# Transformer block: latent attention, gated recurrence, Fourier mixing, gated MLP

A Trainium2 kernel in Tile, and a series of changes to it. Each change is traced through the code, then its result is given.

A setup stage turns the conditioning vectors into modulation rows and gains. A first main stage then walks the 256-token context block and four 512-token blocks: `prep` normalises and transposes a block into high and low float32r halves, and `token_major` and `feature_major` multiply them with streamed weights by three matmuls per product. `hgrn`, `attention_in`, `values_in` and `fourier_in` consume the PSUM accumulators and leave intermediate results in DRAM tiles. Later stages do the Fourier sums, the attention with its softmax, the output projection and the gated MLP. Tile creates all semaphores from tile accesses, so what can stall the kernel is the number of slots per tag and the order in which a tag's tiles are first written.

## The inputs

The reference program's inputs, by name, type and shape:

~~~text
x: float32 [1, 2048, 1024]
c: float32 [1, 1024]
ctx: float32 [1, 256, 1024]
c_ctx: float32 [1024]
w_mod: float32 [1, 1024, 6144]
b_mod: float32 [1, 6144]
norm1_g: float32 [1, 1024]
norm2_g: float32 [1, 1024]
w_in: float32 [1, 1024, 2752]
q_norm_g: float32 [1, 256]
w_uq: float32 [1, 256, 768]
kv_norm_g: float32 [1, 128]
w_ukv: float32 [1, 128, 1024]
lb_param: float32 [1, 2, 512]
hg_norm_g: float32 [1, 256]
w_fourier: float32 [1, 256, 256]
w_out: float32 [1, 1024, 1024]
w_gate_up: float32 [1, 1024, 5632]
w_down: float32 [1, 2816, 1024]
final_norm_g: float32 [1024]
~~~

## The kernel

This version passes the check below. Parts that the changes do not touch are left out, as marked.

~~~python
import math
from contextlib import ExitStack
import numpy as np
import concourse.bass as bass
import concourse.tile as tile
from concourse import mybir
from concourse._compat import with_exitstack
F32 = mybir.dt.float32
F32R = mybir.dt.float32r
U8 = mybir.dt.uint8
AF = mybir.ActivationFunctionType
ALU = mybir.AluOpType
AX = mybir.AxisListType
PSUM = bass.MemoryType.PSUM
DRAM = bass.MemoryType.DRAM
P = 128
D = 1024
KT = D // P
SEQ = 2048
CTX = 256
NTOK = SEQ + CTX
TB = 512
NB = SEQ // TB
EPS = 1e-6
HID = 2816
HT = HID // P
NKEY = NTOK // P
C_CKV, C_KR, C_HQ, C_HFF, C_HFB, C_HI, C_HG, C_FN = 256, 384, 448, 960, 1472, 1984, 2240, 2496
V_C, V_CC, V_N1, V_N2, V_BM, V_LB, V_QG, V_ROWS = 0, 8, 16, 24, 32, 80, 88, 90
def strided(t, offset, dims):
    a = t[:]
    return bass.AP(tensor=a.tensor, offset=a.offset + offset, ap=[list(a.ap[0])] + [list(d) for d in dims])
# ... lines 33 to 38 left out
):
    nc = tc.nc
    pe, act, dve, pool, sp = nc.tensor, nc.scalar, nc.vector, nc.gpsimd, nc.sync
    dram = ctx.enter_context(tc.tile_pool(name="dram", bufs=1, space=DRAM))
    const = ctx.enter_context(tc.tile_pool(name="const", bufs=1))
    mlap = [dram.tile([CTX if b == NB else TB, 512], F32, name=f"mlap{b}") for b in range(NB + 1)]
    wts = dram.tile([P, 4096], F32, name="wts")
    dsbs = [dram.tile([4, P, 4, 64], F32, name=f"dsbs{b}") for b in range(NB + 1)]
    uva = dram.tile([NB - 1, TB, 512], F32, name="uva")
    uvz = dram.tile([TB, 512], F32, name="uvz")
    gates = [dram.tile([TB, 256], F32, name=f"gates{b}") for b in range(NB)]
    qbs = [dram.tile([4, P, TB], F32, name=f"qbs{b}") for b in range(NB)]
    os_ = [dram.tile([TB, 256], F32, name=f"os{b}") for b in range(NB)]
    mixt = [dram.tile([D, TB], F32, name=f"mixt{b}") for b in range(NB)]
    def hi(eng, dst, src):
        if eng is pool:
            pool.tensor_scalar(dst, src, 1.0, 0.0, ALU.mult, ALU.add)
        elif eng is act:
            act.copy(dst, src)
        else:
            dve.tensor_copy(dst, src)
    def lo(dst, src, h, eng=None):
        (eng or dve).tensor_tensor(dst, src, h, ALU.subtract)
    def mm3(ps, ah, al, bh, bl, first, last):
        pe.matmul(ps, ah, bl, start=first, stop=False)
        pe.matmul(ps, ah, bh, start=False, stop=False)
        pe.matmul(ps, al, bh, start=False, stop=last)
    ident = const.tile([P, P], F32, name="ident")
    sp.dma_start(ident, k_ident)
    half = const.tile([P, 16], F32, name="half")
    dve.memset(half, -0.5)
    vecs = const.tile([P, V_ROWS], F32, name="vecs")
    modt = const.tile([P, 2, 16], F32, name="modt")
    mod2t = const.tile([P, 16], F32, name="mod2t")
    gain1 = const.tile([P, 2, 8], F32, name="gain1")
    gain2 = const.tile([P, 8], F32, name="gain2")
    lbt = const.tile([P, 8], F32, name="lbt")
    omlb = const.tile([P, 8], F32, name="omlb")
    csil = const.tile([P, 16], F32, name="csil")
    qg = const.tile([P, 2], F32, name="qg")
    fbs = const.tile([P, 4, NKEY], F32, name="fbs")
    ones = const.tile([P, P], F32, name="ones")
    dve.memset(ones, 1.0)
    def rstd(rp, ssq, n, scale, name):
        m = rp.tile([P, 16], F32, tag="rs_m", name=name + "m")
        r = rp.tile([P, 16], F32, tag="rs_r", name=name + "r")
        pool.tensor_scalar(m[:, :n], ssq, scale, EPS, ALU.mult, ALU.add)
        pool.tensor_tensor(r[:, :n], m[:, :n], half[:, :n], ALU.pow)
        return r
    with ExitStack() as ph:
        pad = ph.enter_context(tc.tile_pool(name="p0pad", bufs=1))
        pad.tile([P, 112 * 256], F32, name="pad0")
        pl = ph.enter_context(tc.tile_pool(name="p0", bufs=1, reuse_waits="tile"))
        wpl = ph.enter_context(tc.tile_pool(name="p0w", bufs=3, reuse_waits="tile"))
        ps0 = ph.enter_context(tc.tile_pool(name="p0ps", bufs=1, reuse_waits="tile", space=PSUM))
        rows = pl.tile([V_ROWS, P], F32, name="rows")
        for r0, n, src in (
            (V_C, 8, c.rearrange("o (k p) -> (o k) p", p=P)),
            (V_CC, 8, c_ctx.rearrange("(k p) -> k p", p=P)),
            (V_N1, 8, norm1_g.rearrange("o (k p) -> (o k) p", p=P)),
            (V_N2, 8, norm2_g.rearrange("o (k p) -> (o k) p", p=P)),
            (V_BM, 48, b_mod.rearrange("o (k p) -> (o k) p", p=P)),
            (V_LB, 8, lb_param.rearrange("o d (k p) -> (o d k) p", p=P)),
            (V_QG, 2, q_norm_g.rearrange("o (k p) -> (o k) p", p=P)),
        ):
            sp.dma_start(rows[r0:r0 + n, :], src)
        pst = ps0.tile([P, V_ROWS], F32, name="pst")
        pe.transpose(pst, rows, ident[:V_ROWS, :V_ROWS])
        dve.tensor_copy(vecs, pst)
        act.activation(csil, vecs[:, V_C:V_C + 16], AF.Silu)
        lbv = vecs[:, V_LB:V_LB + 8]
        le = pl.tile([P, 8], F32, name="le")
        ls = pl.tile([P, 8], F32, name="ls")
# ... lines 112 to 117 left out
        pm = [ps0.tile([2, 512], F32, name=f"pm{n}") for n in range(4)]
        cv = csil.rearrange("p (w k) -> p k w", w=2)
        for kt in range(KT):
            wt = wpl.tile([P, 2048], F32, name="wt")
            sp.dma_start(wt, w_mod[0, kt * P:(kt + 1) * P, 0:2048])
            for n in range(4):
                pe.matmul(pm[n], cv[:, kt, :], wt[:, n * 512:(n + 1) * 512], start=kt == 0, stop=kt == KT - 1)
        mrow = pl.tile([2, 2048], F32, name="mrow")
        for n in range(4):
            (act.copy if n % 2 else dve.tensor_copy)(mrow[:, n * 512:(n + 1) * 512], pm[n])
        pmt = ps0.tile([P, 16, 2], F32, name="pmt")
# ... lines 129 to 133 left out
    with ExitStack() as ph:
        b4 = ph.enter_context(tc.tile_pool(name="p1b4", bufs=4, reuse_waits="tile"))
        e2 = ph.enter_context(tc.tile_pool(name="p1e2", bufs=2, reuse_waits="tile"))
        ea = ph.enter_context(tc.tile_pool(name="p1ea", bufs=1, reuse_waits="tile"))
        wp = ph.enter_context(tc.tile_pool(name="p1w", bufs=2, reuse_waits="tile"))
        xmp = ph.enter_context(tc.tile_pool(name="p1xm", bufs=9, reuse_waits="tile"))
        odd = ph.enter_context(tc.tile_pool(name="p1odd", bufs=1, reuse_waits="tile"))
        cp = ph.enter_context(tc.tile_pool(name="p1c", bufs=1, reuse_waits="tile"))
        b1 = ph.enter_context(tc.tile_pool(name="p1b1", bufs=1, reuse_waits="tile"))
        b2 = ph.enter_context(tc.tile_pool(name="p1b2", bufs=2, reuse_waits="tile"))
        e1 = ph.enter_context(tc.tile_pool(name="p1e1", bufs=1, reuse_waits="tile"))
        eb = ph.enter_context(tc.tile_pool(name="p1eb", bufs=1, reuse_waits="tile"))
        hp = [ph.enter_context(tc.tile_pool(name="p1even", bufs=1, reuse_waits="tile")), odd]
        pss = ph.enter_context(tc.tile_pool(name="p1pss", bufs=2, reuse_waits="tile", space=PSUM))
        psm = ph.enter_context(tc.tile_pool(name="p1psm", bufs=4, reuse_waits="tile", space=PSUM))
        ps1 = ph.enter_context(tc.tile_pool(name="p1ps1", bufs=1, reuse_waits="tile", space=PSUM))
        masks = cp.tile([P, 5, TB], U8, name="masks")
        maskf = b1.tile([P, 5, P], F32, tag="kt", name="maskf")
# ... lines 152 to 154 left out
        kvg = eb.tile([P, 128], F32, name="kvg")
        sp.dma_start(kvg, kv_norm_g[0:1, :].to_broadcast([P, 128]))
        cwh = e1.tile([P, 2, 512], F32R, name="cwh")
        cwl = e1.tile([P, 2, 512], F32R, name="cwl")
        bd = e1.tile([P, 2, P], F32, tag="zh", name="bd")
        sp.dma_start(bd, k_dft64.rearrange("s p q -> p s q"))
        wf = e1.tile([P, 2, 256], F32, tag="zl", name="wf")
        sp.dma_start(wf, w_fourier[0].rearrange("(k p) n -> p k n", p=P))
        for k in range(2):
            pcw = psm.tile([P, 512], F32, tag="mm", name="pcw")
# ... lines 165 to 169 left out
        for h in range(4):
            state[h] = b2.tile([P, 64], F32, tag=f"S{h}", bufs=6, name=f"S{h}_i")
            dve.memset(state[h], 0.0)
        blocks = [(ctx_in[0], 1, 0, CTX, NB)] + [(x[0], 0, b * TB, TB, b) for b in range(NB)]
        def load_w(cols, n, k0, nk, eng):
            raw = wp.tile([P, 1536], F32, tag="wraw", bufs=3, name="wraw")
            wh = wp.tile([P, 1536], F32R, tag="wh", name="wh")
            wl = wp.tile([P, 1536], F32R, tag="wl", name="wl")
# ... lines 178 to 187 left out
        def pieces(n):
            step = min(4, 1536 // n)
            return [(k0, min(step, KT - k0)) for k0 in range(0, KT, step)]
        def prep(blk):
            src, w, t0, T, bi = blk
            nt = T // P
            xs = []
            ssq = e2.tile([P, 4], F32, tag="ssq", name="ssq")
            for t in range(nt):
                xt = b4.tile([P, D], F32, tag="xt", name="xt")
                sp.dma_start(xt, src[t0 + t * P:t0 + (t + 1) * P, :])
                junk = ea.tile([P, D], mybir.dt.bfloat16, tag="junk", name="junk")
                act.activation(junk, xt, AF.Square, accum_out=ssq[:, t:t + 1])
                xs.append(xt)
            r = rstd(e2, ssq[:, :nt], nt, 1.0 / D, "rx")
            for t in range(nt):
                dve.tensor_scalar(xs[t], xs[t], r[:, t:t + 1], None, ALU.mult)
            xh, xl = [], []
            for k in range(KT):
                pt = ps1.tile([P, TB], F32, tag="tp", name="ptx")
                for t in range(nt):
                    pe.transpose(pt[:, t * P:(t + 1) * P], xs[t][:, k * P:(k + 1) * P], ident)
                xm = e2.tile([P, TB], F32, tag="xmt", name="xmt")
                act.activation(xm[:, :T], pt[:, :T], AF.Identity, bias=modt[:, w, k:k + 1], scale=gain1[:, w, k:k + 1])
                if w == 0:
                    h = xmp.tile([P, TB], F32R, tag="xh", name="xh")
                    l = xmp.tile([P, TB], F32R, tag="xl", name="xl")
                else:
                    if k % 4 == 0:
                        ch = e1.tile([P, 1024], F32R, tag=("zh", "zl")[k // 4], name="xch")
                    if k % 2 == 0 and k < 4:
                        cl = e1.tile([P, 512], F32R, tag="uv", bufs=2, name="xcl")
                    if k == 4:
                        cl = ea.tile([P, 1024], F32R, tag="pt", name="xcl2")
                    h = ch[:, k % 4 * CTX:(k % 4 + 1) * CTX]
                    l = cl[:, k % 2 * CTX:(k % 2 + 1) * CTX] if k < 4 else cl[:, (k - 4) * CTX:(k - 3) * CTX]
                hi(pool, h[:, :T], xm[:, :T])
                lo(l[:, :T], xm[:, :T], h[:, :T])
                xh.append(h)
                xl.append(l)
            return xh, xl
        def token_major(xm, blk, cols):
            T = blk[3]
            n = sum(wd for _, wd in cols)
            acc = [psm.tile([P, 512], F32, tag="mm", name="acc") for _ in range(T // P)]
            for k0, nk in pieces(n):
                wh, wl = load_w(cols, n, k0, nk, pool if T == TB else act)
                for k in range(nk):
                    kk = k0 + k
                    for t in range(T // P):
                        ts = slice(t * P, (t + 1) * P)
                        mm3(acc[t][:, :n], xm[0][kk][:, ts], xm[1][kk][:, ts], wh[:, k, :], wl[:, k, :],
                            kk == 0, kk == KT - 1)
            return acc
        def feature_major(xm, blk, cols):
            T = blk[3]
            n = sum(wd for _, wd in cols)
            acc = [psm.tile([P, TB], F32, tag="mm", name="accf") for _ in range(n // P)]
            for k0, nk in pieces(n):
                wh, wl = load_w(cols, n, k0, nk, pool if T == TB else act)
                for k in range(nk):
                    kk = k0 + k
                    for f in range(n // P):
                        fs = slice(f * P, (f + 1) * P)
                        mm3(acc[f][:, :T], wh[:, k, fs], wl[:, k, fs], xm[0][kk][:, :T], xm[1][kk][:, :T],
                            kk == 0, kk == KT - 1)
            return acc
        def hgrn(blk, h, acc, vt):
            lat = blk[1] == 0
            T = blk[3]
            nch = T // P
            bi = blk[4]
            ch0 = 4 * bi
            hs = slice(h * 64, (h + 1) * 64)
            if lat:
                pq, pff, pfb = acc
            else:
                pff, pfb = acc
            if lat:
                f3 = hp[h % 2].tile([P, 3, T], F32, tag="f3", name="f3")
                k2 = hp[h % 2].tile([P, 2, T], F32, tag="k2", name="k2")
            else:
                f3 = ea.tile([P, 2, T], F32, tag="rope", name="f3c")
                k2 = ea.tile([P, 2, T], F32, tag="junk", name="k2c")
            act.activation(f3[:, 0, :], pff[:, :T], AF.Sigmoid)
            act.activation(f3[:, 1, :], pfb[:, :T], AF.Sigmoid)
            for d in range(2):
                i = d * 4 + h
                pool.tensor_scalar(f3[:, d, :], f3[:, d, :], omlb[:, i:i + 1], lbt[:, i:i + 1], ALU.mult, ALU.add)
            pool.tensor_scalar(k2, f3[:, 0:2, :], -1.0, 1.0, ALU.mult, ALU.add)
            if lat:
                pool.tensor_scalar(f3[:, 2, :], f3[:, 0, :], 1.0, 0.0, ALU.mult, ALU.add)
                q = hp[h % 2].tile([P, T], F32, tag="q", name="q")
                act.activation(q, pq[:, :T], AF.Sigmoid)
                dve.tensor_tensor(q, pq[:, :T], q, ALU.mult)
                q2 = hp[h % 2].tile([P, 2, T], F32, tag="q2", name="q2")
                dve.tensor_tensor(q2, f3[:, 1:3, :], strided(q, 0, [[0, 2], [1, T]]), ALU.mult)
                kd = b1.tile([P, T], F32, tag="kd", name="kd")
                dve.tensor_tensor(kd, k2[:, 0, :], k2[:, 1, :], ALU.add)
                pr = b1.tile([P, TB], F32, tag="pr", name="pr")
            tt = f3
            ns = 3 if lat else 2
            m = 1
            while m < P:
                npair = T // (2 * m)
                nb = T // m
                if lat and m <= 16:
                    ku = b2.tile([P, T], F32, tag="ku", name="ku")
                    act.copy(strided(ku, 0, [[2 * m, npair], [m, 2], [1, m]]),
                             strided(k2, 0, [[2 * m, npair], [T + m, 2], [1, m]]))
                    psl = pss.tile([P, TB], F32, tag="hs", name="psl")
# ... lines 299 to 306 left out
                elif lat:
                    if m == 32:
                        pf = pss.tile([P, TB], F32, tag="hs", name="pfin")
# ... lines 310 to 325 left out
                nt_ = b1.tile([P, 3, npair], F32, tag=f"tt{m}", name=f"tt{m}")
# ... lines 327 to 331 left out
            kt = b1.tile([P, 2, 4, P], F32, tag="kt", name="kt")
            for d in range(2):
                pk = ps1.tile([P, TB], F32, tag="tp", name="pk")
# ... lines 335 to 337 left out
            pd = ps1.tile([P, 2, 4, 64], F32, tag="ho", name="pd")
# ... lines 339 to 341 left out
            dsb = b2.tile([P, 4, 64], F32, tag="dsb", name="dsb")
# ... lines 343 to 345 left out
            for cc in range(nch):
                sts.append(state[h])
                sn = b2.tile([P, 64], F32, tag=f"S{h}", bufs=6, name=f"S{h}")
                dve.scalar_tensor_tensor(sn, state[h], tt[:, 0, cc:cc + 1], pd[:, 0, cc, :], ALU.mult, ALU.add)
                state[h] = sn
            if lat:
                dve.copy_predicated(pr, masks[:, 4, :], pf)
                act.dma_start(qbs[bi][h], q2[:, 0, :])
                po = ps1.tile([P, 2, 4, 64], F32, tag="ho", name="po")
# ... lines 355 to 358 left out
                ot = b2.tile([P, 4, 64], F32, tag="ot", name="ot")
                act.copy(ot, po[:, 0, :, :])
                act.dma_start(os_[bi][:, hs].rearrange("(c p) n -> p c n", p=P), ot)
        def fourier_in(xm, blk):
            acc = feature_major(xm, blk, [(C_FN, 256)])
            zh = e1.tile([P, 2, TB], F32R, tag="zh", name="zh")
            zl = e1.tile([P, 2, TB], F32R, tag="zl", name="zl")
            for f in range(2):
                hi(act, zh[:, f, :], acc[f])
                lo(zl[:, f, :], acc[f], zh[:, f, :])
            for t in range(4):
                ts = slice(t * P, (t + 1) * P)
                pu = psm.tile([P, 512], F32, tag="mm", name="pu")
                for f in range(2):
                    mm3(pu, zh[:, f, ts], zl[:, f, ts], cwh[:, f, :], cwl[:, f, :], f == 0, f == 1)
                uv = e1.tile([P, 512], F32, tag="uv", bufs=2, name="uv")
                act.copy(uv, pu)
                sp.dma_start((uva[blk[4]] if blk[4] < NB - 1 else uvz)[t * P:(t + 1) * P, :], uv)
        def attention_in(xm, blk):
            _, w, t0, T, bi = blk
            lat = w == 0
            nt = T // P
            c0 = 0 if lat else C_CKV
            acc = token_major(xm, blk, [(c0, 448 - c0)])
            pt = ea.tile([P, 4, 448], F32, tag="pt", name="pt")
            sq = e2.tile([P, 2, 4], F32, tag="sq", name="sq")
            for t in range(nt):
                act.copy(pt[:, t, c0:448], acc[t][:, :448 - c0])
                junk = ea.tile([P, D], mybir.dt.bfloat16, tag="junk", name="junk2")
                if lat:
                    act.activation(junk[:, :256], pt[:, t, 0:256], AF.Square, accum_out=sq[:, 0, t:t + 1])
                act.activation(junk[:, 256:384], pt[:, t, 256:384], AF.Square, accum_out=sq[:, 1, t:t + 1])
            rq = rstd(e2, sq[:, 0, :], 4, 1.0 / 256, "rq") if lat else None
            rk = rstd(e2, sq[:, 1, :nt], nt, 1.0 / 128, "rk")
            for t in range(nt):
                if lat:
                    dve.tensor_scalar(pt[:, t, 0:256], pt[:, t, 0:256], rq[:, t:t + 1], None, ALU.mult)
                dve.scalar_tensor_tensor(pt[:, t, 256:384], pt[:, t, 256:384], rk[:, t:t + 1], kvg, ALU.mult, ALU.mult)
            if lat:
                rope = ea.tile([P, 2, 4, 64], F32, tag="rope", name="rope")
                for s in range(2):
                    sp.dma_start(rope[:, s], k_rope[s, t0:t0 + TB, :].rearrange("(c p) n -> p c n", p=P))
                ra = eb.tile([P, 4, 64], F32, tag="ra", name="ra")
                rb = eb.tile([P, 4, 64], F32, tag="rb", name="rb")
                kr = pt[:, :, 384:448]
                dve.tensor_tensor(ra, kr, rope[:, 0], ALU.mult)
                krv = kr.rearrange("p c (a s n) -> p c a s n", a=2, s=2)
                rbv = rb.rearrange("p c (a s n) -> p c a s n", a=2, s=2)
                snv = rope[:, 1].rearrange("p c (a s n) -> p c a s n", a=2, s=2)
                for s in range(2):
                    dve.tensor_tensor(rbv[:, :, :, s, :], krv[:, :, :, 1 - s, :], snv[:, :, :, s, :], ALU.mult)
                dve.tensor_tensor(kr, ra, rb, ALU.add)
            sp.dma_start(mlap[bi][:, c0:448].rearrange("(c p) n -> p c n", p=P), pt[:, :nt, c0:448])
            sp.dma_start(mlap[bi][:, 448:512].rearrange("(c p) n -> p c n", p=P), pt[:, :nt, 384:448])
        def attention_weights():
            dve.tensor_scalar(qg, vecs[:, V_QG:V_QG + 2], 1.0 / math.sqrt(192.0), None, ALU.mult)
            uq = ea.tile([P, 2, 4, 192], F32, tag="pt", name="uq")
            sp.dma_start(uq, w_uq[0].rearrange("(k p) (h n) -> p k h n", p=P, h=4))
            ukv = e1.tile([P, 4, 2, P], F32, tag="zh", name="ukv")
            sp.dma_start(ukv, w_ukv[0].rearrange("p (h s n) -> p h s n", h=4, s=2))
            def parts(src, shape, o):
                h = e1.tile([P, 512], F32R, tag="uv", bufs=2, name="wph")
                hv = h.rearrange("p (a h n) -> p a h n", a=shape[0], h=shape[1])
                hi(act, hv, src)
                sp.dma_start(wts[:, o:o + 512], h.bitcast(F32))
                l = e1.tile([P, 512], F32R, tag="uv", bufs=2, name="wpl")
                lv = l.rearrange("p (a h n) -> p a h n", a=shape[0], h=shape[1])
                for a in range(shape[0]):
                    lo(lv[:, a], src[:, a], hv[:, a])
                sp.dma_start(wts[:, o + 512:o + 1024], l.bitcast(F32))
            parts(uq[:, :, :, 128:192], (2, 4), 2048)
            parts(strided(ukv, P, [[0, 1], [2 * P, 4], [1, P]]), (1, 4), 3072)
            wabv = wts[:].rearrange("p (x n) -> p x n", n=P)
            for h in range(4):
                pt = pss.tile([P, 512], F32, tag="hs", name="ptw")
                pe.transpose(pt[:, 0:P], ukv[:, h, 0, :], ident)
                for k in range(2):
                    pe.transpose(pt[:, P * (k + 1):P * (k + 2)], uq[:, k, h, 0:128], ident)
                wt = ea.tile([P, 3, P], F32, tag="rope", name="wtt")
                dve.tensor_copy(wt, pt[:, 0:384].rearrange("p (a b) -> p a b", a=3))
                pw = pss.tile([P, 512], F32, tag="hs", name="ptw2")
                for k in range(2):
                    pe.matmul(pw[:, k * P:(k + 1) * P], wt[:, k + 1, :], wt[:, 0, :], start=True, stop=True)
                pwv = pw[:, 0:256].rearrange("p (k n) -> p k n", k=2)
                wh = eb.tile([P, 2, P], F32R, tag="ra", name="wah")
                wl = eb.tile([P, 2, P], F32R, tag="rb", name="wal")
                hi(act, wh, pwv)
                lo(wl, pwv, wh)
                for k in range(2):
                    sp.dma_start(wabv[:, k * 4 + h, :], wh[:, k, :].bitcast(F32))
                    sp.dma_start(wabv[:, 8 + k * 4 + h, :], wl[:, k, :].bitcast(F32))
        def values_in(xm, blk, vp):
            _, w, t0, T, bi = blk
            nt = T // P
            acc = token_major(xm, blk, [(C_HI, 512 if w == 0 else 256)])
            vt = vp.tile([P, 4, 256], F32, tag="vt", name="vt")
            for t in range(nt):
                dve.tensor_copy(vt[:, t, :], acc[t][:, 0:256])
                if w == 0:
                    gt = hp[0].tile([P, 256], F32, tag="gt", bufs=2, name="gt")
                    act.activation(gt, acc[t][:, 256:512], AF.Sigmoid)
                    dve.tensor_tensor(gt, acc[t][:, 256:512], gt, ALU.mult)
                    sp.dma_start(gates[bi][t * P:(t + 1) * P, :], gt)
            return vt
        def head(xm, blk, h, vt):
            cols = [(C_HFF + h * P, P), (C_HFB + h * P, P)]
            if blk[1] == 0:
                cols = [(C_HQ + h * P, P)] + cols
            hgrn(blk, h, feature_major(xm, blk, cols), vt)
        xc = prep(blocks[0])
        vc = values_in(xc, blocks[0], hp[1])
        xm = prep(blocks[1])
        for n, blk in enumerate(blocks[1:]):
            vt = values_in(xm, blk, hp[n % 2])
            end = n + 1 == NB
            if end:
                attention_in(xm, blk)
            for h in range(4):
                if h == 2 and n == 1:
                    attention_weights()
                if n == 0:
                    head(xc, blocks[0], h, vc)
                    if h == 3:
                        attention_in(xc, blocks[0])
                if h == 3 and not end:
                    nxm = prep(blocks[n + 2])
                head(xm, blk, h, vt)
            if not end:
                attention_in(xm, blk)
            fourier_in(xm, blk)
            if not end:
                xm = nxm
    gpool = ctx.enter_context(tc.tile_pool(name="gpool", bufs=1, side="right", reuse_waits="tile"))
    g1b = gpool.tile([P, D], F32, name="g1b")
    g2b = gpool.tile([P, D], F32, name="g2b")
    tail = ctx.enter_context(ExitStack())
    tailps = ctx.enter_context(ExitStack())
    with ExitStack() as ph:
        vp = tail.enter_context(tc.tile_pool(name="p3v", bufs=1, side="right", reuse_waits="tile"))
        qp1 = ph.enter_context(tc.tile_pool(name="p3q1", bufs=1, reuse_waits="tile"))
        qp2 = ph.enter_context(tc.tile_pool(name="p3q2", bufs=2, reuse_waits="tile"))
        cp = ph.enter_context(tc.tile_pool(name="p3c", bufs=1, reuse_waits="tile"))
        psp = tailps.enter_context(tc.tile_pool(name="p3psp", bufs=2, reuse_waits="tile", space=PSUM))
        pso = tailps.enter_context(tc.tile_pool(name="p3pso", bufs=1, reuse_waits="tile", space=PSUM))
        wvh = vp.tile([P, 4, P], F32R, name="wvh")
        wvl = vp.tile([P, 4, P], F32R, name="wvl")
        ckh = vp.tile([P, NKEY, P], F32R, name="ckh")
        ckl = vp.tile([P, NKEY, P], F32R, name="ckl")
        wpeh = cp.tile([P, 2, 256], F32R, name="wpeh")
        wpel = cp.tile([P, 2, 256], F32R, name="wpel")
        wabh = cp.tile([P, 2, 4, P], F32R, name="wabh")
        wabl = cp.tile([P, 2, 4, P], F32R, name="wabl")
        kth = cp.tile([P, NTOK], F32R, name="kth")
        ktl = cp.tile([P, NTOK], F32R, name="ktl")
        kp = cp.tile([P, NTOK], F32R, name="kp")
        def keys(g):
            kv = qp2.tile([P, 2, 256], F32, tag=f"q{g // 2 % 4}", name="kv")
# ... lines 516 to 518 left out
            pt = ps1.tile([P, 512], F32, tag=f"p{'ab'[g // 2 % 2]}{g // 4 % 2}", name="ptk")
# ... lines 520 to 527 left out
        def queries(b):
            t0 = b * TB
            qp = qp1.tile([P, 4, 4, 2, 64], F32, tag="qp", name="qp")
            cq = qp1.tile([P, 4, 256], F32, tag="cq", name="cq")
            sp.dma_start(cq, mlap[b][:, 0:256].rearrange("(c p) n -> p c n", p=P))
            rope = qp1.tile([P, 2, 4, 64], F32, tag="rope", name="rope3")
            for s in range(2):
                sp.dma_start(rope[:, s], k_rope[s, t0:t0 + TB, :].rearrange("(c p) n -> p c n", p=P))
            ch = qp1.tile([P, 2, TB], F32R, tag="ch", name="ch")
            cl = qp1.tile([P, 2, TB], F32R, tag="cl", name="cl")
            heads = [None] * 4
            def normed(k):
                pt = psp.tile([P, 512], F32, tag="pt", name="ptq")
                for t in range(4):
                    pe.transpose(pt[:, t * P:(t + 1) * P], cq[:, t, k * P:(k + 1) * P], ident)
                cs = qp0.tile([P, TB], F32, tag="cs", name="cs")
                dve.tensor_scalar(cs, pt, qg[:, k:k + 1], None, ALU.mult)
                hi(pool, ch[:, k], cs)
                lo(cl[:, k], cs, ch[:, k])
            def rotated(t):
                pa = psp.tile([P, 512], F32, tag="pt", name="ptp")
# ... lines 549 to 551 left out
                ra = qp0.tile([P, 4, 64], F32, tag="ra3", name="ra3")
                rb = qp0.tile([P, 4, 64], F32, tag="rb3", name="rb3")
# ... lines 554 to 562 left out
            def absorbed(h):
                heads[h] = [qp2.tile([P, TB], F32R, tag=f"q{i}", name=f"q{i}") for i in range(4)]
                pa = psp.tile([P, 512], F32, tag="pt", name="pta")
                for k in range(2):
                    mm3(pa, wabh[:, k, h, :], wabl[:, k, h, :], ch[:, k], cl[:, k], k == 0, k == 1)
                hi(act, heads[h][0], pa)
                lo(heads[h][1], pa, heads[h][0])
            def turned(h):
                pt = psp.tile([P, 512], F32, tag="pt", name="ptp2")
                for t in range(4):
                    pe.transpose(pt[:, t * P:(t + 1) * P], qp[:, t, h].rearrange("p s n -> p (s n)"), ident)
                hi(act, heads[h][2], pt)
                lo(heads[h][3], pt, heads[h][2])
            first = [lambda k=k: normed(k) for k in range(2)] + [lambda t=t: rotated(t) for t in range(4)]
            return first, [[lambda h=h: absorbed(h), lambda h=h: turned(h)] for h in range(4)], heads
        with ExitStack() as early:
            zp = early.enter_context(tc.tile_pool(name="p2z", bufs=1, side="right", reuse_waits="tile"))
            zi = [early.enter_context(tc.tile_pool(name=f"p2z{i}", bufs=1, side="right", reuse_waits="tile")) for i in range(4)]
            ps1 = early.enter_context(tc.tile_pool(name="p2ps1", bufs=1, side="right", reuse_waits="tile", space=PSUM))
            zs = {}
            def sums(late):
                for i in range(4):
                    g = zp.tile([P, 4, 512], F32, tag="g4", bufs=2, name="g4")
# ... lines 586 to 597 left out
                    h = zi[i].tile([P, 2, 512], F32R, tag="zh", name=f"zh{i}")
                    l = zi[i].tile([P, 2, 512], F32R, tag="zl", name=f"zl{i}")
# ... lines 600 to 602 left out
            qp0 = ph.enter_context(tc.tile_pool(name="p3q0", bufs=1, reuse_waits="tile"))
# ... lines 604 to 613 left out
            rp = ph.enter_context(tc.tile_pool(name="p3r", bufs=2, reuse_waits="tile"))
            bf = early.enter_context(tc.tile_pool(name="p2f", bufs=1, reuse_waits="tile"))
            yt = [bf.tile([P, SEQ], F32, name=f"yt{f}") for f in range(2)]
            def spectrum(off, n, parts, at, nf, mirrored):
                pa = [ps1.tile([P, 512], F32, tag=f"pa{f}", name=f"pa{f}") for f in range(2)]
                pb = [ps1.tile([P, 512], F32, tag=f"pb{f}", name=f"pb{f}") for f in range(2)]
                for i in range(4):
                    tbs = []
                    step = 2 * n if n <= 258 else n
                    for q in range(0, 2 * n, step):
                        tr = bf.tile([P, 516], F32, tag="tr", bufs=2, name="tr")
                        th = bf.tile([P, 516], F32R, tag="th", bufs=3, name="th")
                        tl = bf.tile([P, 516], F32R, tag="tl", bufs=3, name="tl")
# ... lines 627 to 651 left out
        b4 = tail.enter_context(tc.tile_pool(name="p3b4", bufs=4, side="right", reuse_waits="tile"))
        tp = tail.enter_context(tc.tile_pool(name="p3t", bufs=1, side="right", reuse_waits="tile"))
        b1 = ph.enter_context(tc.tile_pool(name="p3b1", bufs=1, reuse_waits="tile"))
        b2 = ph.enter_context(tc.tile_pool(name="p3b2", bufs=2, reuse_waits="tile"))
        pss = ph.enter_context(tc.tile_pool(name="p3pss", bufs=5, side="right", reuse_waits="tile", space=PSUM))
        hgb = b1.tile([P, 256], F32, name="hgb")
        sp.dma_start(hgb, hg_norm_g[0:1, :].to_broadcast([P, 256]))
        bstate = rp.tile([P, 4, 64], F32, tag="sb", bufs=3, name="sb_i")
        dve.memset(bstate, 0.0)
        back = {"s": bstate}
        def fetch(b, cc):
            ds = rp.tile([P, 4, 64], F32, tag="ds", name="ds")
# ... lines 664 to 667 left out
            qb = rp.tile([P, 4, P], F32, tag="qb", name="qb")
            sp.dma_start(qb, qbs[b][:, :, ts].rearrange("h p t -> p h t"))
            o = rp.tile([P, 256], F32, tag="o", name="o")
            sp.dma_start(o, os_[b][ts, :])
            gt = rp.tile([P, 256], F32, tag="gt", name="gt2")
# ... lines 673 to 676 left out
        def readout(i):
# ... lines 678 to 682 left out
            if b < NB:
                ts = slice(cc * P, (cc + 1) * P)
                qb, o, gt = more
                po = psp.tile([P, 512], F32, tag="pt", name="po2")
# ... lines 687 to 689 left out
            sn = rp.tile([P, 4, 64], F32, tag="sb", bufs=3, name="sb")
# ... lines 691 to 695 left out
            sq = b1.tile([P, 256], F32, tag="sq2", name="sq2")
            pool.tensor_tensor(sq, o, o, ALU.mult)
            ss = b2.tile([P, 4], F32, tag="ss", name="ss")
            dve.tensor_reduce(ss, sq.rearrange("p (h v) -> p h v", v=64), AX.X, ALU.add)
            r = rstd(b2, ss, 4, 1.0 / 64, "rh")
            sg = b1.tile([P, 256], F32, tag="sg2", name="sg2")
# ... lines 702 to 705 left out
            def turned():
                pt = psp.tile([P, 512], F32, tag="pt", name="ptr2")
                for f in range(2):
                    pe.transpose(pt[:, f * P:(f + 1) * P], sg[:, f * P:(f + 1) * P], ident)
                ht = b2.tile([P, 2, P], F32, tag="ht", name="ht")
                act.copy(ht, pt[:, 0:256].rearrange("p (f t) -> p f t", f=2))
                sp.dma_start(mixt[b][512:768, ts].rearrange("(f p) t -> p f t", p=P), ht)
            return turned
        def score_bank(u, j):
# ... lines 715 to 718 left out
            if j == 0:
                u["mx"] = rp.tile([P, 16], F32, tag="mx", bufs=4, name="mx")
                u["p"] = b4.tile([P, NTOK], F32, tag="p", name="p")
                u["s"] = []
            s = pss.tile([P, 512], F32, tag="sc", name="sc")
# ... lines 724 to 734 left out
        def turn(ps, g):
            pt = psp.tile([P, 2, 256], F32, tag="pt", name="ptv")
            for i in range(2):
                for u in range(2):
                    pe.transpose(pt[:, i, u * P:(u + 1) * P], ps[u]["p"][:, (2 * g + i) * P:(2 * g + i + 1) * P], ident)
            th = tp.tile([P, 2, 256], F32R, tag="pth", bufs=4, name="pth")
            tl = tp.tile([P, 2, 256], F32R, tag="ptl", bufs=4, name="ptl")
            hi(act, th, pt)
            lo(tl, pt, th)
            return th, tl
        def gather(po, c0, g, t):
            for i in range(2):
                k = 2 * g + i
                mm3(po[:, c0:c0 + 256], ckh[:, k, :], ckl[:, k, :], t[0][:, i, :], t[1][:, i, :],
                    k == 0, k == NKEY - 1)
        def weights(u):
            pr = psp.tile([P, 512], F32, tag="pt", name="ptrc")
            for t in range(4):
                pe.transpose(pr[:, t * P:(t + 1) * P], strided(u["rc"], t, [[0, P]]), ident)
            u["rb"] = tp.tile([P, TB], F32, tag="rbc", name="rbc")
            act.copy(u["rb"], pr)
        def finish(b, h, po, rb):
            on = tp.tile([P, TB], F32, tag="on", name="on")
            dve.tensor_tensor(on, po, rb, ALU.mult)
            oh = tp.tile([P, TB], F32R, tag="oh", name="oh")
            ol = tp.tile([P, TB], F32R, tag="ol", name="ol")
            hi(pool, oh, on)
            lo(ol, on, oh)
            def values():
                pv = psp.tile([P, 512], F32, tag="pt", name="ptvu")
                mm3(pv, wvh[:, h], wvl[:, h], oh, ol, True, True)
                at = tp.tile([P, TB], F32, tag="at", bufs=2, name="at")
                act.copy(at, pv)
                (act if b * 4 + h == 15 else sp).dma_start(mixt[b][h * P:(h + 1) * P, :], at)
            return values
        def modulation(j, n):
# ... lines 771 to 773 left out
            def part(k0):
                if k0 == 0:
                    st["acc"] = b1.tile([P, 512], F32, tag="macc", name="macc")
                acc = st["acc"]
                for kt in range(k0, k0 + 2):
                    wt = b2.tile([P, 512], F32, tag="wm", name="wm")
                    sp.dma_start(wt, w_mod[0, kt * P:(kt + 1) * P, col:col + 512])
                    if kt == 0:
                        dve.tensor_scalar(acc, wt, csil[:, 0:1], None, ALU.mult)
                    else:
                        dve.scalar_tensor_tensor(acc, wt, csil[:, kt:kt + 1], acc, ALU.mult, ALU.add)
            def total():
                acc = st["acc"]
                pb = psp.tile([P, 512], F32, tag="pt", name="pb")
                if dst is not None:
                    bb = b2.tile([P, 512], F32, tag="wm", name="bb")
# ... lines 790 to 798 left out
        LAG = 2
# ... lines 800 to 827 left out
        for b in range(NB):
            nxt = None
            for h in range(4):
# ... lines 831 to 840 left out
                po = pso.tile([P, TB], F32, tag="po", name="po3")
                rc = tp.tile([P, 4], F32, tag="rc", bufs=2, name="rc")
# ... lines 843 to 852 left out
    with ExitStack() as ph:
        b2 = ph.enter_context(tc.tile_pool(name="p5b2", bufs=2, reuse_waits="tile"))
        hp = ph.enter_context(tc.tile_pool(name="p5h", bufs=13, reuse_waits="tile"))
        psd = ph.enter_context(tc.tile_pool(name="p5psd", bufs=4, side="right", reuse_waits="tile", space=PSUM))
        def split_w(loads, n):
            raw = b2.tile([P, 2048], F32, tag="wr", name="wr")
            h = b2.tile([P, 2048], F32R, tag="wh5", name="wh5")
            l = b2.tile([P, 2048], F32R, tag="wl5", name="wl5")
            for dst, src in loads(raw):
                sp.dma_start(dst, src)
            hi(pool, h[:, :n], raw[:, :n])
            lo(l[:, :n], raw[:, :n], h[:, :n])
            return h, l
        def hidden_pair():
            return (hp.tile([P, TB], F32R, tag="hh", name="hh"),
                    hp.tile([P, TB], F32R, tag="hl", name="hl"))
        def rows_by_cols(ah, al, w, kts, evac):
            last = len(kts) - 1
            for n in range(2):
                acc = [psd.tile([P, 512], F32, tag="dn", name="dn") for _ in range(4)]
                for i0 in range(0, len(kts), 4):
                    ni = min(4, len(kts) - i0)
                    def loads(raw):
                        return [(raw[:, :ni * 512].rearrange("p (k n) -> p k n", k=ni),
                                 w[kts[i0] * P:(kts[i0] + ni) * P, n * 512:(n + 1) * 512]
                                 .rearrange("(k p) n -> p k n", p=P))]
# ... lines 879 to 885 left out
                for t in range(4):
                    evac(t, n, acc[t])
        def add_gated(xs, gb):
            def evac(t, n, acc):
                ns = slice(n * 512, (n + 1) * 512)
                dve.tensor_tensor(acc, acc, gb[:, ns], ALU.mult)
                dve.tensor_tensor(xs[t][:, ns], acc, xs[t][:, ns], ALU.add)
            return evac
        def mean_squares(xs):
            sq = b2.tile([P, 4], F32, tag="sq5", name="sq5")
            for t in range(4):
                junk = b1.tile([P, D], mybir.dt.bfloat16, tag="junk5", name="junk5")
                act.activation(junk, xs[t], AF.Square, accum_out=sq[:, t:t + 1])
            return rstd(b2, sq, 4, 1.0 / D, "r5")
        def final(b, xs):
            add = add_gated(xs, g2b)
            sq = b2.tile([P, 4, 2], F32, tag="sq5f", name="sq5f")
            rs = b2.tile([P, 4, 2], F32, tag="rs5f", name="rs5f")
            def evac(t, n, acc):
                add(t, n, acc)
                junk = b1.tile([P, D], mybir.dt.bfloat16, tag="junk5", name="junk5f")
# ... lines 907 to 921 left out
        def mixed(b):
            mh, ml = [], []
            for k in range(KT):
                raw = b2.tile([P, TB], F32, tag="mr", name="mr")
                sp.dma_start(raw, mixt[b][k * P:(k + 1) * P, :])
                h, l = hidden_pair()
                hi(act, h, raw)
                lo(l, raw, h)
                mh.append(h)
                ml.append(l)
            return mh, ml
        def project(b, m):
            xs = []
            for t in range(4):
                xt = b1.tile([P, D], F32, tag="xt5", bufs=8, name="xt5")
                sp.dma_start(xt, x[0, b * TB + t * P:b * TB + (t + 1) * P, :])
                xs.append(xt)
            rows_by_cols(m[0], m[1], w_out[0], list(range(KT)), add_gated(xs, g1b))
            return xs
        def second_norm(xs):
# ... lines 942 to 944 left out
            for t in range(4):
                y = b1.tile([P, D], F32, tag="xn5", bufs=4, name="xn5")
                pool.tensor_scalar(y, xs[t], r[:, t:t + 1], 1.0, ALU.mult, ALU.mult)
                xn.append(y)
            for k in range(KT):
                pt = psg.tile([P, TB], F32, tag="gu", name="pt5")
                for t in range(4):
                    pe.transpose(pt[:, t * P:(t + 1) * P], xn[t][:, k * P:(k + 1) * P], ident)
                xo = b1.tile([P, TB], F32, tag="sg", bufs=3, name="xo")
                act.activation(xo, pt, AF.Identity, bias=mod2t[:, k:k + 1], scale=gain2[:, k:k + 1])
                h = xp.tile([P, TB], F32R, tag="x2h", name="x2h")
                l = xp.tile([P, TB], F32R, tag="x2l", name="x2l")
# ... lines 957 to 961 left out
        def gate_up(x2, j0, nj):
            xh, xl = x2
            hh, hl = [], []
            for j in range(j0, j0 + nj):
                def loads(raw):
                    rv = raw.rearrange("p (g k n) -> p g k n", g=2, k=KT)
                    return [(rv[:, g], w_gate_up[0, :, g * HID + j * P:g * HID + (j + 1) * P]
                             .rearrange("(k p) n -> p k n", p=P)) for g in range(2)]
# ... lines 970 to 973 left out
                for g in range(2):
                    acc = psg.tile([P, TB], F32, tag="gu", name="gu")
# ... lines 976 to 978 left out
                sg = b1.tile([P, TB], F32, tag="sg", bufs=3, name="sg")
# ... lines 980 to 987 left out
        HH = HT // 2
# ... lines 989 to 995 left out
        xp = ph.enter_context(tc.tile_pool(name="p5x", bufs=8, reuse_waits="tile"))
        b1 = ph.enter_context(tc.tile_pool(name="p5b1", bufs=1, reuse_waits="tile"))
        cp = ph.enter_context(tc.tile_pool(name="p5c", bufs=1, reuse_waits="tile"))
        psg = ph.enter_context(tc.tile_pool(name="p5psg", bufs=4, reuse_waits="tile", space=PSUM))
        fgb = cp.tile([P, D], F32, name="fgb")
# ... lines 1001 to 1015 left out
_INS = ['x', 'c', 'ctx', 'c_ctx', 'w_mod', 'b_mod', 'norm1_g', 'norm2_g', 'w_in', 'q_norm_g', 'w_uq', 'kv_norm_g',
# ... lines 1017 to 1037 left out
    def table(fn, n):
        return fn(2 * np.pi * ((tt * n[None, :]) % SEQ) / SEQ) / math.sqrt(SEQ * 64)
# ... lines 1040 to 1043 left out
_OUTS = [((1, SEQ, D), 'float32')]
def kernel(**inputs):
# ... lines 1046 to 1049 left out
    for name, a in [(n, inputs[n]) for n in _INS] + list(constants().items()):
        a = np.ascontiguousarray(a)
        arrays[f"in_{name}_dram"] = a
        args.append(nc.dram_tensor(f"in_{name}_dram", a.shape, mybir.dt.from_np(a.dtype), kind="ExternalInput").ap())
    for i, (shape, dtype) in enumerate(_OUTS):
        dt = mybir.dt.from_np(np.dtype(dtype))
        args.append(nc.dram_tensor(f"out_{i}_dram", shape, dt, kind="ExternalOutput").ap())
# ... lines 1057 to 1061 left out
~~~

## The check

Each version is built for the chip and then run in the instruction-level simulator with its race detector on. The run must end, and the outputs must be finite and agree with the reference within bounds. A version can fail by a data race (a PSUM bank conflict among them), a semaphore race, a deadlock, NaN or inf, wrong values, a read of memory that it has not written, or a refusal by the build. The simulator fills memory that was never written with NaN and refuses most reads of bytes that still belong to an earlier tile. Tile gives a tile its slot at its first write; tiles of one tag take their slots in the order in which the code first writes them, while other ready work may be reordered; a deadlock over slots is found when the kernel is built.

## Change 1, to the kernel above

~~~diff
--- before.py
+++ after.py
@@ -263,17 +263,13 @@
                 pq, pff, pfb = acc
             else:
                 pff, pfb = acc
-            if lat:
-                f3 = hp[h % 2].tile([P, 3, T], F32, tag="f3", name="f3")
-                k2 = hp[h % 2].tile([P, 2, T], F32, tag="k2", name="k2")
-            else:
-                f3 = ea.tile([P, 2, T], F32, tag="rope", name="f3c")
-                k2 = ea.tile([P, 2, T], F32, tag="junk", name="k2c")
+            f3 = hp[h % 2].tile([P, 3, T], F32, tag="f3", name="f3")
             act.activation(f3[:, 0, :], pff[:, :T], AF.Sigmoid)
             act.activation(f3[:, 1, :], pfb[:, :T], AF.Sigmoid)
             for d in range(2):
                 i = d * 4 + h
                 pool.tensor_scalar(f3[:, d, :], f3[:, d, :], omlb[:, i:i + 1], lbt[:, i:i + 1], ALU.mult, ALU.add)
+            k2 = hp[h % 2].tile([P, 2, T], F32, tag="k2", name="k2")
             pool.tensor_scalar(k2, f3[:, 0:2, :], -1.0, 1.0, ALU.mult, ALU.add)
             if lat:
                 pool.tensor_scalar(f3[:, 2, :], f3[:, 0, :], 1.0, 0.0, ALU.mult, ALU.add)
@@ -447,46 +443,38 @@
                 for k in range(2):
                     sp.dma_start(wabv[:, k * 4 + h, :], wh[:, k, :].bitcast(F32))
                     sp.dma_start(wabv[:, 8 + k * 4 + h, :], wl[:, k, :].bitcast(F32))
-        def values_in(xm, blk, vp):
+        xm = prep(blocks[0])
+        for n, blk in enumerate(blocks):
             _, w, t0, T, bi = blk
+            lat = w == 0
             nt = T // P
-            acc = token_major(xm, blk, [(C_HI, 512 if w == 0 else 256)])
-            vt = vp.tile([P, 4, 256], F32, tag="vt", name="vt")
+            acc = token_major(xm, blk, [(C_HI, 512 if lat else 256)])
+            vt = hp[(n + 1) % 2].tile([P, 4, 256], F32, tag="vt", name="vt")
             for t in range(nt):
                 dve.tensor_copy(vt[:, t, :], acc[t][:, 0:256])
-                if w == 0:
+                if lat:
                     gt = hp[0].tile([P, 256], F32, tag="gt", bufs=2, name="gt")
                     act.activation(gt, acc[t][:, 256:512], AF.Sigmoid)
                     dve.tensor_tensor(gt, acc[t][:, 256:512], gt, ALU.mult)
                     sp.dma_start(gates[bi][t * P:(t + 1) * P, :], gt)
-            return vt
-        def head(xm, blk, h, vt):
-            cols = [(C_HFF + h * P, P), (C_HFB + h * P, P)]
-            if blk[1] == 0:
-                cols = [(C_HQ + h * P, P)] + cols
-            hgrn(blk, h, feature_major(xm, blk, cols), vt)
-        xc = prep(blocks[0])
-        vc = values_in(xc, blocks[0], hp[1])
-        xm = prep(blocks[1])
-        for n, blk in enumerate(blocks[1:]):
-            vt = values_in(xm, blk, hp[n % 2])
-            end = n + 1 == NB
+            end = n + 1 == len(blocks)
             if end:
                 attention_in(xm, blk)
             for h in range(4):
-                if h == 2 and n == 1:
+                if h == 2 and n == 0:
                     attention_weights()
-                if n == 0:
-                    head(xc, blocks[0], h, vc)
-                    if h == 3:
-                        attention_in(xc, blocks[0])
                 if h == 3 and not end:
-                    nxm = prep(blocks[n + 2])
-                head(xm, blk, h, vt)
+                    nxm = prep(blocks[n + 1])
+                cols = [(C_HFF + h * P, P), (C_HFB + h * P, P)]
+                if lat:
+                    cols = [(C_HQ + h * P, P)] + cols
+                accf = feature_major(xm, blk, cols)
+                hgrn(blk, h, accf, vt)
             if not end:
                 attention_in(xm, blk)
-            fourier_in(xm, blk)
-            if not end:
+            if lat:
+                fourier_in(xm, blk)
+            if n + 1 < len(blocks):
                 xm = nxm
     gpool = ctx.enter_context(tc.tile_pool(name="gpool", bufs=1, side="right", reuse_waits="tile"))
     g1b = gpool.tile([P, D], F32, name="g1b")
~~~

The change makes the context block the first iteration of the main loop, takes its `f3` and `k2` from `hp`, and runs `attention_weights` in that iteration. Two things are to be checked: whether `uq`, `ukv` and `wph` can get the slots of `xcl2`, `xch` and `xcl` without a circular wait, and whether `hgrn` on the context block reads only written parts of `f3`, `k2` and `vt`.

`prep(blocks[0])` puts `xch` in tags `zh` and `zl`, two `xcl` in `uv` (`bufs=2`) and `xcl2` in `pt` (one slot). `ukv`, `wph` and `uq` come next in `zh`, `uv` and `pt`, so they wait for the last matmuls on the context tiles, in `attention_in(xm, blk)`. Each context head takes two of four `mm` slots, which the `Sigmoid` reads into `f3` empty; `attention_in` then takes two. The context heads' tags, such as `f3`, `k2`, `tp`, `ho` and `mm`, are not those of `attention_weights`: `pt`, `zh`, `uv`, `hs`, `rope`, `ra`, `rb`. `prep(blocks[1])`, ahead of `attention_in`, finds its `xh` and `xl` slots free. So the last matmuls run and the slots come free. The context `pt` then waits for `uq`, whose readers need no `mm` slot. No wait is circular.

`f3` has three rows; the two `Sigmoid` calls fill rows 0 and 1, and row 2 is filled only `if lat`. `k2` is written whole from `f3[:, 0:2, :]`, and `ns` is 2. The untouched lines fitted the removed two-row `f3c`, so for the context block they name no row 2. `vt` keeps its shape; `nt` and `nch` are both 2.

Verdict: it passes the check.

Result: the version passed the check.

## Change 2, to the kernel above

~~~diff
--- before.py
+++ after.py
@@ -476,13 +476,13 @@
             for h in range(4):
                 if h == 2 and n == 1:
                     attention_weights()
+                if h == 3 and not end:
+                    nxm = prep(blocks[n + 2])
                 if n == 0:
                     head(xc, blocks[0], h, vc)
-                    if h == 3:
-                        attention_in(xc, blocks[0])
-                if h == 3 and not end:
-                    nxm = prep(blocks[n + 2])
                 head(xm, blk, h, vt)
+            if n == 0:
+                attention_in(xc, blocks[0])
             if not end:
                 attention_in(xm, blk)
             fourier_in(xm, blk)
~~~

The change moves `prep(blocks[n + 2])` ahead of `head(xc, blocks[0], h, vc)` and calls `attention_in(xc, blocks[0])` after the head loop. Two things are to be checked: whether `xch`, `xcl` and `xcl2` are released before later tiles of their tags need the slots, and whether the last context head's `pk` and `k2c` can finish without waiting on work that itself waits for them.

The last matmuls on `xch`, `xcl` and `xcl2` are those of `attention_in(xc, blocks[0])`. The next tiles of their tags are that call's `pt` and the `zh`, `zl` and `uv` of `fourier_in`, all later in the code. The matmuls need two `mm` slots, free once both `h == 3` heads' `accf` are read into `f3c`, `f3` and `q`. They run, so the first place holds.

Block 1's eight `xh` live until `fourier_in(xm, blk)`, and `xh` has nine slots. `prep(blocks[2])` gets one for `k` = 0; `k` = 1 waits. The two `xmt` slots hold `k` = 1 and 2, so `ptx` for `k` = 3 keeps the only `tp` slot. The last context head's `pk` now stands behind `ptx` of `k` = 7. `k2c` reaches `kt` and `pd` through `pk`, so it keeps the only `junk` slot.

The context's `junk2` needs that slot. Without it `sq`, `rk` and the store never come, and the context's `pt` stays. Block 1's four `acc` fill all four `mm` slots, waiting for the next `pt`. `fourier_in`'s `accf` gets none, block 1's `xh` is never released, and the circle closes.

Verdict: it deadlocks.

Result: the version deadlocked.

~~~text
DeadlockException: Deadlock detected!
Tile xt_3600 (needed by I-3601, InstDMACopy from kernel.py::198) is waiting for a slot of tag 'xt' (without tag= or offset=, a tile's tag is its name) of pool 'p1b4' (bufs=4); all of that tag's slots are held by xt_1791, xt_1795, xt_1799, xt_1803.
Tile xh_1833 (needed by I-1835, InstTensorScalarPtr from kernel.py::55) is waiting for a slot of tag 'xh' (without tag= or offset=, a tile's tag is its name) of pool 'p1xm' (bufs=9); all of that tag's slots are held by xh_1822, xh_472, xh_483, xh_494, xh_505, xh_516, xh_527, xh_538, xh_549.
Tile ptx_1859 (needed by I-1860, InstMatmult from kernel.py::209) is waiting for a slot of tag 'tp' of pool 'p1ps1' (bufs=1); all of that tag's slots are held by ptx_1848.
[cut]
~~~

## Change 3, on top of change 1

~~~diff
--- before.py
+++ after.py
@@ -209,18 +209,8 @@
                     pe.transpose(pt[:, t * P:(t + 1) * P], xs[t][:, k * P:(k + 1) * P], ident)
                 xm = e2.tile([P, TB], F32, tag="xmt", name="xmt")
                 act.activation(xm[:, :T], pt[:, :T], AF.Identity, bias=modt[:, w, k:k + 1], scale=gain1[:, w, k:k + 1])
-                if w == 0:
-                    h = xmp.tile([P, TB], F32R, tag="xh", name="xh")
-                    l = xmp.tile([P, TB], F32R, tag="xl", name="xl")
-                else:
-                    if k % 4 == 0:
-                        ch = e1.tile([P, 1024], F32R, tag=("zh", "zl")[k // 4], name="xch")
-                    if k % 2 == 0 and k < 4:
-                        cl = e1.tile([P, 512], F32R, tag="uv", bufs=2, name="xcl")
-                    if k == 4:
-                        cl = ea.tile([P, 1024], F32R, tag="pt", name="xcl2")
-                    h = ch[:, k % 4 * CTX:(k % 4 + 1) * CTX]
-                    l = cl[:, k % 2 * CTX:(k % 2 + 1) * CTX] if k < 4 else cl[:, (k - 4) * CTX:(k - 3) * CTX]
+                h = xmp.tile([P, TB], F32R, tag="xh", name="xh")
+                l = xmp.tile([P, TB], F32R, tag="xl", name="xl")
                 hi(pool, h[:, :T], xm[:, :T])
                 lo(l[:, :T], xm[:, :T], h[:, :T])
                 xh.append(h)
~~~

The change lets `prep` write the context block's `h` and `l` into `xmp` tiles tagged `xh` and `xl`, as for the other blocks. Two things are to be checked: whether every read of the context block's tiles stays within the `T` columns written, and whether nine buffers per tag carry the context block and the following `prep` without a circular wait.

For the context block `T` is 256, and `hi` and `lo` write columns 0 to 255 of 512-column `xh` and `xl` tiles. `lo` reads `h[:, :T]`. `token_major` slices `ts` for `t in range(T // P)`, two slices that end at column 256. `feature_major` reads `xm[0][kk][:, :T]` and `xm[1][kk][:, :T]`. `fourier_in` runs only `if lat`. No read goes past the written columns.

The context holds eight of nine slots per tag. At `h == 3`, `prep(blocks[1])` takes the ninth for `k` = 0, and `k` = 1 waits for the context's first `xh`. Meanwhile `ptx` holds the single `tp` slot, so the last context head's `pk` waits behind it. That head's two `accf` do not need `pk`: the `Sigmoid` calls read them into `f3` of `hp[1]`, whose earlier user, head 1, has its `pk` ahead of `ptx`. `attention_in` then gets two `mm` slots for `acc`, and its matmuls, the last readers of the context tiles, need neither `tp` nor `junk` nor `pt`. They finish, all eight slots come free, `prep` goes on and `pk` follows.

Verdict: it passes the check.

Result: the version passed the check.

## Change 4, on top of change 3

~~~diff
--- before.py
+++ after.py
@@ -85,27 +85,50 @@
         pool.tensor_scalar(m[:, :n], ssq, scale, EPS, ALU.mult, ALU.add)
         pool.tensor_tensor(r[:, :n], m[:, :n], half[:, :n], ALU.pow)
         return r
+    p1 = ctx.enter_context(ExitStack())
+    b4 = p1.enter_context(tc.tile_pool(name="p1b4", bufs=4, reuse_waits="tile"))
+    def load_x(blk):
+        src, w, t0, T, bi = blk
+        xs = []
+        for t in range(T // P):
+            xt = b4.tile([P, D], F32, tag="xt", name="xt")
+            sp.dma_start(xt, src[t0 + t * P:t0 + (t + 1) * P, :])
+            xs.append(xt)
+        return xs
+    blocks = [(ctx_in[0], 1, 0, CTX, NB)] + [(x[0], 0, b * TB, TB, b) for b in range(NB)]
     with ExitStack() as ph:
         pad = ph.enter_context(tc.tile_pool(name="p0pad", bufs=1))
-        pad.tile([P, 112 * 256], F32, name="pad0")
+        pad.tile([P, 96 * 256], F32, name="pad0")
+        padps = ph.enter_context(tc.tile_pool(name="p0padps", bufs=2, space=PSUM))
+        padps.tile([P, 512], F32, name="pad1")
         pl = ph.enter_context(tc.tile_pool(name="p0", bufs=1, reuse_waits="tile"))
-        wpl = ph.enter_context(tc.tile_pool(name="p0w", bufs=3, reuse_waits="tile"))
+        wpl = ph.enter_context(tc.tile_pool(name="p0w", bufs=4, reuse_waits="tile"))
         ps0 = ph.enter_context(tc.tile_pool(name="p0ps", bufs=1, reuse_waits="tile", space=PSUM))
-        rows = pl.tile([V_ROWS, P], F32, name="rows")
+        first = pl.tile([V_N1, P], F32, name="first")
+        rest = pl.tile([V_ROWS - V_N1, P], F32, name="rest")
+        sp.dma_start(first[0:8, :], c.rearrange("o (k p) -> (o k) p", p=P))
+        sp.dma_start(first[8:16, :], c_ctx.rearrange("(k p) -> k p", p=P))
+        sp.dma_start(ident, k_ident)
+        wts0 = []
+        def mod_rows(kt):
+            wt = wpl.tile([P, 2048], F32, name="wt")
+            sp.dma_start(wt, w_mod[0, kt * P:(kt + 1) * P, 0:2048])
+            wts0.append(wt)
+        mod_rows(0)
         for r0, n, src in (
-            (V_C, 8, c.rearrange("o (k p) -> (o k) p", p=P)),
-            (V_CC, 8, c_ctx.rearrange("(k p) -> k p", p=P)),
             (V_N1, 8, norm1_g.rearrange("o (k p) -> (o k) p", p=P)),
             (V_N2, 8, norm2_g.rearrange("o (k p) -> (o k) p", p=P)),
             (V_BM, 48, b_mod.rearrange("o (k p) -> (o k) p", p=P)),
             (V_LB, 8, lb_param.rearrange("o d (k p) -> (o d k) p", p=P)),
             (V_QG, 2, q_norm_g.rearrange("o (k p) -> (o k) p", p=P)),
         ):
-            sp.dma_start(rows[r0:r0 + n, :], src)
+            sp.dma_start(rest[r0 - V_N1:r0 - V_N1 + n, :], src)
         pst = ps0.tile([P, V_ROWS], F32, name="pst")
-        pe.transpose(pst, rows, ident[:V_ROWS, :V_ROWS])
-        dve.tensor_copy(vecs, pst)
+        pe.transpose(pst[:, 0:V_N1], first, ident[:V_N1, :V_N1])
+        dve.tensor_copy(vecs[:, 0:V_N1], pst[:, 0:V_N1])
         act.activation(csil, vecs[:, V_C:V_C + 16], AF.Silu)
+        pe.transpose(pst[:, V_N1:V_ROWS], rest, ident[:V_ROWS - V_N1, :V_ROWS - V_N1])
+        dve.tensor_copy(vecs[:, V_N1:V_ROWS], pst[:, V_N1:V_ROWS])
         lbv = vecs[:, V_LB:V_LB + 8]
         le = pl.tile([P, 8], F32, name="le")
         ls = pl.tile([P, 8], F32, name="ls")
~~~

The change opens `p1b4` in a new stack `p1`, adds `load_x` and `mod_rows`, resizes the setup pools, and splits `rows` into `first` and `rest`. Two things are to be checked: whether the two transposes through `pst` fill `vecs` with the columns its readers expect, and whether SBUF holds `p1`'s `p1b4` together with every pool opened while `p1` stays open.

`first` has 16 rows, `c` at 0 to 7 and `c_ctx` at 8 to 15, which are `V_C` and `V_CC`. `rest` has 74 rows filled at `r0 - V_N1`: 8, 8, 48, 8 and 2 rows, 74 in all, so none stays unwritten. The transposes land in `pst[:, 0:V_N1]` and `pst[:, V_N1:V_ROWS]`, and the two copies fill columns 0 to 89 of `vecs`. Both share a bank, but the Trainium skill's PSUM page says a starting matmul clears only flag bits, not other bytes. `ident` is loaded twice with the same values, both ahead of the transposes.

In setup `pad0` shrinks from 112 to 96 KiB per partition, the fourth `wt` buffer adds 8 KiB, and the split rows add 512 bytes: less than before. PSUM holds `pst`, four `pm` tiles, `pmt` and two `pad1` banks, eight. Slots belong to tags; `load_x` is new, nothing in the diff calls it, and the main stage rebinds `b4` to its own pool. So `p1`'s `p1b4` has no tile and takes no space. The extra `wt` of `mod_rows(0)` has no reader and is released after its load.

Verdict: it passes the check.

Result: the version passed the check.
